# Timing of the residual-add events in the last down-projection step of each FFN pass, inside the event-sorted manual schedule

A Trainium2 kernel in Tile, reviewed for correctness before it was run.

## The reference

~~~python
import jax, jax.numpy as jnp
from jax import lax
import numpy as np
D_MODEL = 1024
BATCH = 1
SEQ = 2048
DEPTH = 1
DEC_BATCH = 1
DEC_SEQ = 64
PAST_LEN = 256
CHUNK = 64
Q_BLOCK = 128
MLA_HEADS = 8
MLA_NOPE = 64
MLA_ROPE = 32
MLA_QK = MLA_NOPE + MLA_ROPE
MLA_V = 64
MLA_Q_RANK = 384
MLA_KV_RANK = 256
ROPE_THETA = 10000.0
GLA_HEADS = 4
GLA_DK = 64
GLA_DV = 128
GLA_GATE_RANK = 16
GLA_TAU = 16.0
MIX_WIDTH = MLA_HEADS * MLA_V + GLA_HEADS * GLA_DV
FFN_DIM = 2816
CONV_W = 3
EPS = 1e-6
COL_SIZES = (MLA_Q_RANK, MLA_KV_RANK, MLA_ROPE, GLA_HEADS * GLA_DK, GLA_HEADS * GLA_DK,
             GLA_HEADS * GLA_DV, GLA_GATE_RANK, GLA_HEADS * GLA_DV)
IN_COLS = (MLA_Q_RANK + MLA_KV_RANK + MLA_ROPE + 2 * GLA_HEADS * GLA_DK
           + GLA_HEADS * GLA_DV + GLA_GATE_RANK + GLA_HEADS * GLA_DV)
kernel_name = 'hybrid_mla_gla_convffn_stream_step'
def _rms(x, g):
    xf = x.astype(jnp.float32)
    y = xf * lax.rsqrt(jnp.mean(xf * xf, axis=-1, keepdims=True) + EPS)
    return (y * g.astype(jnp.float32)).astype(x.dtype)
def _rope(x, pos):
    half = MLA_ROPE // 2
    inv = 1.0 / (ROPE_THETA ** (jnp.arange(half, dtype=jnp.float32) / half))
    ang = pos.astype(jnp.float32)[:, None] * inv[None, :]
    cos = jnp.cos(ang)[None, :, None, :]
    sin = jnp.sin(ang)[None, :, None, :]
    xr = x[..., MLA_NOPE:].astype(jnp.float32)
    x1, x2 = xr[..., :half], xr[..., half:]
    rot = jnp.concatenate([x1 * cos - x2 * sin, x2 * cos + x1 * sin], axis=-1).astype(x.dtype)
    return jnp.concatenate([x[..., :MLA_NOPE], rot], axis=-1)
def _split_cols(p):
    out, o = [], 0
    for n in COL_SIZES:
        out.append(p[..., o:o + n])
        o += n
    return out
def _adaln(c, w_ada, b_ada):
    return jnp.split(jax.nn.silu(c) @ w_ada + b_ada, 6, axis=-1)
def _modulate(x, g, shift, scale):
    return _rms(x, g) * (1.0 + scale[:, None, :]) + shift[:, None, :]
def _mla_queries(q_lat, pos, g_qa, w_uq, g_qn):
    B, L, _ = q_lat.shape
    q = (_rms(q_lat, g_qa) @ w_uq).reshape(B, L, MLA_HEADS, MLA_QK)
    return _rope(_rms(q, g_qn), pos)
def _mla_keys(ckv, kpe, pos, w_ukv, g_kn):
    B, L, _ = ckv.shape
    kv = (ckv @ w_ukv).reshape(B, L, MLA_HEADS, MLA_NOPE + MLA_V)
    k_nope, v = kv[..., :MLA_NOPE], kv[..., MLA_NOPE:]
    k_pe = jnp.broadcast_to(kpe[:, :, None, :], (B, L, MLA_HEADS, MLA_ROPE)).astype(k_nope.dtype)
    k = jnp.concatenate([k_nope, k_pe], axis=-1)
    return _rope(_rms(k, g_kn), pos), v
def _attend(q, k, v, q_pos, k_pos):
    s = jnp.einsum('bqhd,bkhd->bhqk', q, k, preferred_element_type=jnp.float32) * (MLA_QK ** -0.5)
    visible = (k_pos[None, :] // CHUNK) <= (q_pos[:, None] // CHUNK)
    s = jnp.where(visible[None, None], s, jnp.finfo(jnp.float32).min)
    p = jax.nn.softmax(s, axis=-1).astype(v.dtype)
    return jnp.einsum('bhqk,bkhd->bqhd', p, v)
def _gla_log_forget(g_lr, w_a2, b_a2):
    z = (g_lr @ w_a2 + b_a2).astype(jnp.float32)
    return jax.nn.log_sigmoid(z) / GLA_TAU
def _gla_chunk(q, k, v, lg, s0):
    q, k, v = (t.astype(jnp.float32) for t in (q, k, v))
    L = q.shape[2]
    b = jnp.cumsum(lg, axis=2)
    causal = jnp.tril(jnp.ones((L, L), dtype=bool))
    diff = b[:, :, :, None, :] - b[:, :, None, :, :]
    decay = jnp.exp(jnp.where(causal[None, None, :, :, None], diff, -jnp.inf))
    a = jnp.einsum('bhid,bhjd,bhijd->bhij', q, k, decay)
    o = (jnp.einsum('bhij,bhje->bhie', a, v)
         + jnp.einsum('bhid,bhde->bhie', q * jnp.exp(b), s0))
    b_last = b[:, :, -1, :]
    s = (jnp.exp(b_last)[..., None] * s0
         + jnp.einsum('bhjd,bhje->bhde', k * jnp.exp(b_last[:, :, None, :] - b), v))
    return o, s
def _conv_ffn(h, hist, p):
    L = h.shape[1]
    a, g = jnp.split(h @ p['w_up'], 2, axis=-1)
    a_ext = jnp.concatenate([hist.astype(a.dtype), a], axis=1)
    conv = p['b_conv']
    for j in range(CONV_W):
        conv = conv + p['w_conv'][j] * a_ext[:, j:j + L]
    y = (jax.nn.gelu(conv) * g) @ p['w_down']
    return y, a_ext[:, L:]
def _mixer_inputs(x, c, p):
    B, L, _ = x.shape
    mods = _adaln(c, p['w_ada'], p['b_ada'])
    h = _modulate(x, p['g_norm1'], mods[0], mods[1])
    q_lat, kv_lat, kpe, gq, gk, gv, g_lr, og = _split_cols(h @ p['w_in'])
    ckv = _rms(kv_lat, p['g_kva'])
    gla = (gq.reshape(B, L, GLA_HEADS, GLA_DK) * (GLA_DK ** -0.5),
           gk.reshape(B, L, GLA_HEADS, GLA_DK),
           gv.reshape(B, L, GLA_HEADS, GLA_DV),
           _gla_log_forget(g_lr, p['w_a2'], p['b_a2']).reshape(B, L, GLA_HEADS, GLA_DK))
    return mods, q_lat, ckv, kpe, gla, og
def _layer_out(x, o_mla, o_gla, og, mods, conv_hist, p):
    B, L, _ = x.shape
    o_gla = _rms(o_gla.astype(x.dtype), p['g_gla']) * jax.nn.silu(og.reshape(B, L, GLA_HEADS, GLA_DV))
    mixed = jnp.concatenate([o_mla.reshape(B, L, MLA_HEADS * MLA_V),
                             o_gla.reshape(B, L, GLA_HEADS * GLA_DV)], axis=-1) @ p['w_out']
    x = x + mods[2][:, None, :] * mixed
    h = _modulate(x, p['g_norm2'], mods[3], mods[4])
    f, new_hist = _conv_ffn(h, conv_hist, p)
    return x + mods[5][:, None, :] * f, new_hist
def _layer_prompt(x, c, p):
    B, L, _ = x.shape
    pos = jnp.arange(L, dtype=jnp.int32)
    mods, q_lat, ckv, kpe, (gq, gk, gv, lg), og = _mixer_inputs(x, c, p)
    q = _mla_queries(q_lat, pos, p['g_qa'], p['w_uq'], p['g_qn'])
    k, v = _mla_keys(ckv, kpe, pos, p['w_ukv'], p['g_kn'])
    nb = L // Q_BLOCK
    q_blocks = q.reshape(B, nb, Q_BLOCK, MLA_HEADS, MLA_QK).swapaxes(0, 1)
    pos_blocks = pos.reshape(nb, Q_BLOCK)
    o_mla = lax.map(lambda blk: _attend(blk[0], k, v, blk[1], pos), (q_blocks, pos_blocks))
    o_mla = o_mla.swapaxes(0, 1).reshape(B, L, MLA_HEADS, MLA_V)
    nc = L // CHUNK
    to_blocks = lambda t: t.reshape(B, nc, CHUNK, GLA_HEADS, t.shape[-1]).transpose(1, 0, 3, 2, 4)
    s0 = jnp.zeros((B, GLA_HEADS, GLA_DK, GLA_DV), jnp.float32)
    def step(s, blk):
        o_b, s_new = _gla_chunk(blk[0], blk[1], blk[2], blk[3], s)
        return s_new, o_b
    s_fin, o_gla = lax.scan(step, s0, (to_blocks(gq), to_blocks(gk), to_blocks(gv), to_blocks(lg)))
    o_gla = o_gla.transpose(1, 0, 3, 2, 4).reshape(B, L, GLA_HEADS, GLA_DV)
    hist0 = jnp.zeros((B, CONV_W - 1, FFN_DIM), x.dtype)
    y, new_hist = _layer_out(x, o_mla, o_gla, og, mods, hist0, p)
    return y, ckv, kpe, s_fin, new_hist
def _layer_sample(x, c, cache_ckv, cache_kpe, s_gla, conv_hist, p):
    B, T, _ = x.shape
    P = cache_ckv.shape[1]
    q_pos = P + jnp.arange(T, dtype=jnp.int32)
    k_pos = jnp.arange(P + T, dtype=jnp.int32)
    mods, q_lat, ckv, kpe, (gq, gk, gv, lg), og = _mixer_inputs(x, c, p)
    q = _mla_queries(q_lat, q_pos, p['g_qa'], p['w_uq'], p['g_qn'])
    ckv_all = jnp.concatenate([cache_ckv.astype(ckv.dtype), ckv], axis=1)
    kpe_all = jnp.concatenate([cache_kpe.astype(kpe.dtype), kpe], axis=1)
    k, v = _mla_keys(ckv_all, kpe_all, k_pos, p['w_ukv'], p['g_kn'])
    o_mla = _attend(q, k, v, q_pos, k_pos)
    hd = lambda t: t.transpose(0, 2, 1, 3)
    o_gla, s_new = _gla_chunk(hd(gq), hd(gk), hd(gv), hd(lg), s_gla.astype(jnp.float32))
    o_gla = o_gla.transpose(0, 2, 1, 3)
    y, new_hist = _layer_out(x, o_mla, o_gla, og, mods, conv_hist, p)
    return y, ckv, kpe, s_new, new_hist
def setup_inputs(seed: int = 0) -> dict:
    key = jax.random.key(seed)
    ks = list(jax.random.split(key, 32))
    def nrm(i, shape, s=1.0):
        return jax.random.normal(ks[i], shape, jnp.float32) * s
    def gain(i, n):
        return 1.0 + nrm(i, (DEPTH, n), 0.02)
    return {
        'x_prompt': nrm(0, (BATCH, SEQ, D_MODEL)),
        'x_sample': nrm(1, (DEC_BATCH, DEC_SEQ, D_MODEL)),
        'c_prompt': nrm(2, (BATCH, D_MODEL)),
        'c_sample': nrm(3, (DEC_BATCH, D_MODEL)),
        'cache_ckv': nrm(4, (DEPTH, DEC_BATCH, PAST_LEN, MLA_KV_RANK)),
        'cache_kpe': nrm(5, (DEPTH, DEC_BATCH, PAST_LEN, MLA_ROPE)),
        'state_gla': nrm(6, (DEPTH, DEC_BATCH, GLA_HEADS, GLA_DK, GLA_DV)),
        'state_ffn_conv': nrm(7, (DEPTH, DEC_BATCH, CONV_W - 1, FFN_DIM)),
        'w_ada': nrm(8, (DEPTH, D_MODEL, 6 * D_MODEL), 0.5 * D_MODEL ** -0.5),
        'b_ada': nrm(9, (DEPTH, 6 * D_MODEL), 0.02),
        'g_norm1': gain(10, D_MODEL),
        'w_in': nrm(11, (DEPTH, D_MODEL, IN_COLS), D_MODEL ** -0.5),
        'g_qa': gain(12, MLA_Q_RANK),
        'w_uq': nrm(13, (DEPTH, MLA_Q_RANK, MLA_HEADS * MLA_QK), MLA_Q_RANK ** -0.5),
        'g_qn': gain(14, MLA_QK),
        'g_kva': gain(15, MLA_KV_RANK),
        'w_ukv': nrm(16, (DEPTH, MLA_KV_RANK, MLA_HEADS * (MLA_NOPE + MLA_V)), MLA_KV_RANK ** -0.5),
        'g_kn': gain(17, MLA_QK),
        'w_a2': nrm(18, (DEPTH, GLA_GATE_RANK, GLA_HEADS * GLA_DK), GLA_GATE_RANK ** -0.5),
        'b_a2': nrm(19, (DEPTH, GLA_HEADS * GLA_DK), 0.1),
        'g_gla': gain(20, GLA_DV),
        'w_out': nrm(21, (DEPTH, MIX_WIDTH, D_MODEL), MIX_WIDTH ** -0.5),
        'g_norm2': gain(22, D_MODEL),
        'w_up': nrm(23, (DEPTH, D_MODEL, 2 * FFN_DIM), D_MODEL ** -0.5),
        'w_conv': nrm(24, (DEPTH, CONV_W, FFN_DIM), CONV_W ** -0.5),
        'b_conv': nrm(25, (DEPTH, FFN_DIM), 0.02),
        'w_down': nrm(26, (DEPTH, FFN_DIM, D_MODEL), FFN_DIM ** -0.5),
    }
def reference(x_prompt, x_sample, c_prompt, c_sample, cache_ckv, cache_kpe, state_gla, state_ffn_conv,
              w_ada, b_ada, g_norm1, w_in, g_qa, w_uq, g_qn, g_kva, w_ukv, g_kn, w_a2, b_a2, g_gla,
              w_out, g_norm2, w_up, w_conv, b_conv, w_down):
    yp, ys = x_prompt, x_sample
    ckv_p, kpe_p, gla_p, conv_p = [], [], [], []
    ckv_s, kpe_s, gla_s, conv_s = [], [], [], []
    for l in range(DEPTH):
        p = {'w_ada': w_ada[l], 'b_ada': b_ada[l], 'g_norm1': g_norm1[l], 'w_in': w_in[l],
             'g_qa': g_qa[l], 'w_uq': w_uq[l], 'g_qn': g_qn[l], 'g_kva': g_kva[l],
             'w_ukv': w_ukv[l], 'g_kn': g_kn[l], 'w_a2': w_a2[l], 'b_a2': b_a2[l],
             'g_gla': g_gla[l], 'w_out': w_out[l], 'g_norm2': g_norm2[l], 'w_up': w_up[l],
             'w_conv': w_conv[l], 'b_conv': b_conv[l], 'w_down': w_down[l]}
        yp, a, b, s, h = _layer_prompt(yp, c_prompt, p)
        ckv_p.append(a); kpe_p.append(b); gla_p.append(s); conv_p.append(h)
        ys, a, b, s, h = _layer_sample(ys, c_sample, cache_ckv[l], cache_kpe[l], state_gla[l],
                                       state_ffn_conv[l], p)
        ckv_s.append(a); kpe_s.append(b); gla_s.append(s); conv_s.append(h)
    return (yp, ys, jnp.stack(ckv_p), jnp.stack(kpe_p), jnp.stack(gla_p), jnp.stack(conv_p),
            jnp.stack(ckv_s), jnp.stack(kpe_s), jnp.stack(gla_s), jnp.stack(conv_s))
_drawn_inputs = setup_inputs
def setup_inputs(seed=0):
    import zlib
    import numpy as np
    out = dict(_drawn_inputs(seed))
    spreads = {}
    factors = {'cache_ckv': 3.493,
     'cache_kpe': 6.719,
     'g_qa': 8.0,
     'w_uq': 3.264,
     'g_qn': 8.0,
     'g_kva': 3.025,
     'g_kn': 8.0,
     'g_gla': 8.0,
     'g_norm2': 2.818,
     'b_conv': 8.0}
    for name, (base, spread) in spreads.items():
        noise = np.random.default_rng([zlib.crc32(name.encode()), seed]).standard_normal(out[name].shape)
        drawn = base * np.exp(spread * noise) if base else spread * noise
        out[name] = __import__('jax').numpy.asarray(drawn.astype(out[name].dtype))
    for name, factor in factors.items():
        out[name] = (out[name] * factor).astype(out[name].dtype)
    return out
~~~

## The kernel before

This version deadlocked:

~~~text
DeadlockException: Deadlock detected!
Tile fst_29021 (needed by I-29022, InstDMACopy from kernel.py::1043) is waiting for a slot of tag 'fst' (without tag= or offset=, a tile's tag is its name) of pool 'fw' (bufs=4); all of that tag's slots are held by fst_28721, fst_28753, fst_28831, fst_28985.
Tile xs_28970 (needed by I-28971, InstDMACopy from kernel.py::1295) is waiting for a slot of tag 'xs' (without tag= or offset=, a tile's tag is its name) of pool 'fw' (bufs=2); all of that tag's slots are held by xs_28952, xs_28964.
If the tiles on a line above must be live at the same time, raise bufs= for their tag or give some of them another tag.
  line 1387, in kernel: nc = _build(arrays)
  line 1369, in _build: with tile.TileContext(nc, schedule_with_timeline_sim=True) as tc:
~~~

Parts that the change does not touch are left out, as marked.

~~~python
from contextlib import ExitStack
import numpy as np
import concourse.bacc as _bacc
import concourse.bass as bass
import concourse.tile as tile
from concourse import mybir
from concourse._compat import with_exitstack
from concourse.bass_utils import run_bass_kernel_spmd as _run
F32 = mybir.dt.float32
F32R = mybir.dt.float32r
BF16 = mybir.dt.bfloat16
U8 = mybir.dt.uint8
AF = mybir.ActivationFunctionType
ALU = mybir.AluOpType
AX = mybir.AxisListType
PSUM = bass.MemoryType.PSUM
DRAM = bass.MemoryType.DRAM
P = 128
D = 1024
KD = D // P
SEQ = 2048
SMP = 64
PAST = 256
NT = SEQ // P
TOK = SEQ + SMP
KEYS = SEQ + PAST + SMP
NKT = 19
HM = 8
NOPE = 64
ROPE = 32
QK = NOPE + ROPE
QR = 384
KVR = 256
GH = 4
GDK = 64
GDV = 128
GR = 16
FF = 2816
NF = FF // P
EPS = 1e-6
SCALE = QK ** -0.5
C_KV = QR
C_GQ = QR + KVR + ROPE
C_GV = C_GQ + 512
C_LR = C_GV + 512
IN_COLS = C_LR + GR + 512
LEVELS = (64, 32, 16, 8, 4, 2, 1)
AHEAD = 2
TAIL = 'hhhsshss'
PASSES = ((0, 4, True), (4, 6, False), (10, 6, False))
HW = 384
PRODUCTS = ((1, 0), (6, 5), (2, 1), (5, 4), (3, 3), (7, 6), (4, 7))
# ... lines 53 to 62 left out
):
    nc = tc.nc
    V, S, G, T, Q = nc.vector, nc.scalar, nc.gpsimd, nc.tensor, nc.sync
    cst = ctx.enter_context(tc.tile_pool(name="cst", bufs=1))
    dr = ctx.enter_context(tc.tile_pool(name="dr", bufs=1, space=DRAM))
    ps = ctx.enter_context(tc.tile_pool(name="ps", bufs=8, space=PSUM))
    sm = ctx.enter_context(tc.tile_pool(name="sm", bufs=4))
    def bank():
        return ps.tile([P, 512], F32, tag="bank", name="bank")
    def const(shape, name, dt=F32):
        return cst.tile(shape, dt, tag=name, name=name)
# ... lines 74 to 83 left out
    def rsqrt(dst, src, scale, bias, n, w):
        m = sm.tile([P, w], F32, tag=f"ms{w}", name="ms")
# ... lines 86 to 91 left out
    hT_d = [dr.tile([P, KD, P if t < NT else SMP], F32, tag=f"hTd{t}", name=f"hT_d{t}") for t in range(NT + 1)]
    qT_d = dr.tile([HM, QK, TOK], F32, tag="qTd", name="qT_d")
    kT_d = dr.tile([HM, QK, KEYS], F32, tag="kTd", name="kT_d")
    v_d = dr.tile([HM, P, NKT, 64], F32, tag="vd", name="v_d")
    mix_d = [dr.tile([512 if g < 4 else SMP, D], F32, tag=f"mixd{g}", name=f"mix_d{g}") for g in range(5)]
    x1_d = dr.tile([TOK, D], F32, tag="x1d", name="x1_d")
    comb_d = [dr.tile([P, 8, 4, 64], F32, tag=f"combd{t}", name=f"comb_d{t}") for t in range(4, NT)]
    gate_d = dr.tile([2, 2, D], F32, tag="gated", name="gate_d")
# ... lines 100 to 102 left out
    rows = [c_0.enter_context(tc.tile_pool(name="r0", bufs=1)).tile([16, P], F32, tag="rows0", name="rows0")]
# ... lines 104 to 127 left out
    def gains(pool):
        rows.append(pool.tile([21, P], F32, tag="rows1", name="rows1", bufs=1))
# ... lines 130 to 144 left out
    def ada_bias(pool, ci):
        bb = pool.tile([2, 512], F32, tag="ada_b", name="ada_b", bufs=2)
        Q.dma_start(bb, b_ada[:, ci * 512:(ci + 1) * 512].partition_broadcast(2))
        return bb
    def ada_w(pool, ci, k, bufs):
        w = pool.tile([P, 512], F32, tag="wst", name="ada_w", bufs=bufs)
        Q.dma_start(w, w_ada[k * P:(k + 1) * P, ci * 512:(ci + 1) * 512])
        return w
    def ada_rows(pool, ci, po, bb):
        mod, half = divmod(ci, 2)
        row = pool.tile([2, 512], F32, tag="ada_r", name="ada_r", bufs=2)
# ... lines 156 to 190 left out
    def stage(pool):
        return pool.tile([P, D], F32, tag="wst", name="wst", bufs=10)
    def ada_later(pool, cis):
        for ci in cis:
            bb = ada_bias(pool, ci)
            acc_ = [pool.tile([P, 512], F32, tag=f"ada_acc{s}", name=f"ada_acc{s}") for s in range(2)]
# ... lines 197 to 207 left out
            for s in range(2):
                parts = [pool.tile([P, 512], F32R, tag="wst", name=f"ada_p{i}", bufs=4) for i in range(2)]
# ... lines 210 to 218 left out
    def norm_rows(pool, x, n, bufs=1):
        junk = pool.tile([P, D], BF16, tag="junk", name="junk", bufs=1)
        ss = sm.tile([P, 1], F32, tag="ss", name="ss")
        S.activation(junk[:n], x[:n], AF.Square, accum_out=ss[:n])
        r = sm.tile([P, 1], F32, tag="r", name="r")
        rsqrt(r[:n], ss[:n], 1.0 / D, EPS, n, 1)
        xn = pool.tile([P, D], F32, tag="xn", name="xn", bufs=bufs)
# ... lines 226 to 241 left out
    G_COLS = ((1024, 272), (0, 512), (512, 512), (1296, 256))
    w_g = {}
    def alloc_wg(pool, c, ks):
        w = G_COLS[c][1]
        for i in range(2):
            t_ = pool.tile([P, len(ks), w], F32R, tag=f"w_g{c}_{ks[0]}_{i}", name=f"w_g{c}_{ks[0]}_{i}")
            for j, k in enumerate(ks):
                w_g[c, k, i] = t_[:, j]
    def load_wg(pool, c, k, bufs):
        c0, w = G_COLS[c]
        s = pool.tile([P, 512], F32, tag="wst", name="wst", bufs=bufs)
# ... lines 253 to 256 left out
    def gla_tile(t, n, seq, src, pos0, tok0):
        hT = wh.tile([P, KD, P], F32, tag="hT", name="hT")
        Q.dma_start(hT[:, :, :n], hT_d[t])
        hs = [wh.tile([P, KD, P], F32R, tag=f"hs{i}", name=f"hs{i}", bufs=2) for i in range(2)]
# ... lines 261 to 273 left out
        lr = wh.tile([P, GR], F32, tag="lr", name="lr")
        S.copy(lr[:n], plr[:n, :GR])
        og = b_.get("wk", wh).tile([P, 512], F32, tag="og", name="og")
# ... lines 277 to 292 left out
        qk = wk.tile([P, 512], F32, tag="qk", name="qk")
        S.activation(qk[:n, :256], pr[1][:n, :256], AF.Copy, scale=GDK ** -0.5)
        S.copy(qk[:n, 256:], pr[1][:n, 256:])
        az = wk.tile([P, 256], F32, tag="az", name="az")
# ... lines 297 to 299 left out
        lg = wk.tile([P, 256], F32, tag="lg", name="lg")
        V.scalar_tensor_tensor(lg[:n], pz[:n, :256], 0.0, az[:n], op0=ALU.min, op1=ALU.subtract)
        lgs = [wk.tile([P, 256], F32R, tag=f"lgs{i}", name=f"lgs{i}") for i in range(2)]
        split(lgs[0][:n], lgs[1][:n], lg[:n])
        dp = wk.tile([P, 256], F32, tag="lg", name="dp")
        G.tensor_tensor(dp[:n], qk[:n, :256], qk[:n, 256:], op=ALU.mult)
        yield "qk1"
        v = wk.tile([P, 512], F32, tag="v", name="v", bufs=2)
# ... lines 308 to 320 left out
        qkT = wk.tile([P, 4, P], F32, tag="qkT", name="qkT")
        V.tensor_copy(qkT[:, :, :n], pt[:, :4 * n].rearrange("p (j t) -> p j t", t=n))
        diag = sm.tile([P, GH], F32, tag="diag", name="diag")
# ... lines 324 to 352 left out
        sg = wk.tile([P, 512], F32, tag="sg", name="sg")
# ... lines 354 to 379 left out
        kl = wk.tile([P, 2 * P], F32, tag="kl", name="kl")
# ... lines 381 to 396 left out
        sq = wk.tile([P, GH, GDV], F32, tag="sqo", name="sqo")
# ... lines 398 to 400 left out
        so = sm.tile([P, GH], F32, tag="so", name="so")
        V.tensor_reduce(so[:n], sq[:n], axis=AX.X, op=ALU.add)
        ro = sm.tile([P, GH], F32, tag="ro", name="ro")
        rsqrt(ro[:n], so[:n], 1.0 / GDV, EPS, n, GH)
        om = wk.tile([P, GH, GDV], F32, tag="om", name="om", bufs=2)
# ... lines 406 to 411 left out
    def gate_constants():
        wa = wh.tile([GR + 1, 256], F32, tag="wa", name="wa")
        Q.dma_start(wa[:GR], w_a2)
        Q.dma_start(wa[GR:], b_a2)
        lrT = [wh.tile([GR + 1, P], F32, tag=f"lrT{i}", name=f"lrT{i}") for i in range(2)]
# ... lines 417 to 419 left out
    def gla_constants(pool, stage_pool):
        sums = pool.tile([P, 9, P], F32R, tag="sums", name="sums")
        masks = pool.tile([P, 8, P], U8, tag="masks", name="masks")
        ggla = pool.tile([P, GDV], F32, tag="ggla", name="ggla")
        Q.dma_start(ggla, g_gla.partition_broadcast(P))
        for dst, src, w in ((sums, c_sums, 3), (masks, c_masks, 4)):
            for l in range(0, dst.shape[1], w):
                s = stage_pool.tile([P, 512], F32, tag="wst", name="wst", bufs=4)
# ... lines 428 to 431 left out
    with ExitStack() as c1:
        w1 = c1.enter_context(tc.tile_pool(name="w1", bufs=1))
        st = c1.enter_context(tc.tile_pool(name="st1", bufs=2))
        wk = c1.enter_context(tc.tile_pool(name="wk1", bufs=1))
        c_u = c1.enter_context(ExitStack())
        wu = c_u.enter_context(tc.tile_pool(name="wu", bufs=1))
        w_q = [wu.tile([P, 3, HM * QK], F32R, tag=f"w_q{i}", name=f"w_q{i}") for i in range(2)]
        w_kv = [wu.tile([P, 2, 1024], F32R, tag=f"w_kv{i}", name=f"w_kv{i}") for i in range(2)]
        c_m = c1.enter_context(ExitStack())
        wm = c_m.enter_context(tc.tile_pool(name="wm", bufs=1))
        w_m = [wm.tile([P, KD, C_GQ], F32R, tag=f"w_m{i}", name=f"w_m{i}") for i in range(2)]
        gkva = w1.tile([P, KVR], F32, tag="gkva", name="gkva")
        grope = [w1.tile([P, 64], F32, tag=f"grope{i}", name=f"grope{i}") for i in range(2)]
        def rope(dst, src, tab, n, h):
            bc = lambda a, w: a.unsqueeze(1).to_broadcast([n, h, w])
            t1 = wk.tile([P, h, 32], F32, tag=f"ro1_{h}", name="ro1")
            t2 = wk.tile([P, h, 32], F32, tag=f"ro2_{h}", name="ro2")
# ... lines 449 to 452 left out
        def heads_T(src, n, dst_dram, tok0, scale):
            o = wk.tile([QK, HM, P], F32, tag="headT", name="headT", bufs=1)
# ... lines 455 to 464 left out
        def rope_table(pos0, n):
            tab = wk.tile([P, 64], F32, tag="tab", name="tab", bufs=4)
            Q.dma_start(tab[:n], c_rope[pos0:pos0 + n])
            return tab
        def keys(ckv, kpe, n, tab, kt):
            jk = wk.tile([P, 32], F32, tag="jk", name="jk")
            skp = sm.tile([P, 1], F32, tag="skp", name="skp")
            S.activation(jk[:n], kpe[:n], AF.Square, accum_out=skp[:n])
            kr = wk.tile([P, 1, 32], F32, tag="kr", name="kr", bufs=2)
            tk = wk.tile([P, 64], F32, tag="tk", name="tk", bufs=2)
            V.tensor_tensor(tk[:n], tab[:n], grope[1][:n], op=ALU.mult)
            rope(kr[:n], kpe[:n].unsqueeze(1), tk, n, 1)
            cT = [wk.tile([P, 2, P], F32R, tag=f"cT{i}", name=f"cT{i}") for i in range(2)]
# ... lines 478 to 489 left out
            sk = sm.tile([P, HM], F32, tag="sk", name="sk")
            vs = wk.tile([P, HM, 64], F32, tag="vs", name="vs", bufs=2)
            for c in range(2):
                v4 = po[c][:n].rearrange("p (h e) -> p h e", e=P)
                sq = wk.tile([P, 4, NOPE], F32, tag="sqk", name="sqk")
# ... lines 495 to 497 left out
            rk = sm.tile([P, HM], F32, tag="rk", name="rk")
# ... lines 499 to 503 left out
            ks = wk.tile([P, HM, QK], F32, tag="ks", name="ks")
# ... lines 505 to 513 left out
        def mla_tile(t, n, seq, src, pos0, tok0):
            x = wk.tile([P, D], F32, tag="x", name="x", bufs=2)
# ... lines 516 to 519 left out
            hT = wk.tile([P, KD, P], F32, tag="hT", name="hT")
            modulate_T(xn, n, 0, seq, hT)
            Q.dma_start(hT_d[t], hT[:, :, :n])
            hs = [wk.tile([P, KD, P], F32R, tag=f"hs{i}", name=f"hs{i}", bufs=2) for i in range(2)]
# ... lines 524 to 531 left out
            jq = wk.tile([P, QR], BF16, tag="jq", name="jq")
            ssq = sm.tile([P, 1], F32, tag="ssq", name="ssq")
            S.activation(jq[:n], pa[:n, :QR], AF.Square, accum_out=ssq[:n])
            rq = sm.tile([P, 1], F32, tag="rq", name="rq")
            rsqrt(rq[:n], ssq[:n], 1.0 / QR, EPS, n, 1)
            jc = wk.tile([P, KVR], BF16, tag="jc", name="jc")
            ssc = sm.tile([P, 1], F32, tag="ssc", name="ssc")
            S.activation(jc[:n], pb[:n, :KVR], AF.Square, accum_out=ssc[:n])
            rc = sm.tile([P, 1], F32, tag="rc", name="rc")
            rsqrt(rc[:n], ssc[:n], 1.0 / KVR, EPS, n, 1)
            ql = wk.tile([P, QR], F32, tag="ql", name="ql")
            V.tensor_scalar(ql[:n], pa[:n, :QR], rq[:n], None, op0=ALU.mult)
            ckv = wk.tile([P, KVR], F32, tag="ckv", name="ckv", bufs=2)
            V.scalar_tensor_tensor(ckv[:n], pb[:n, :KVR], rc[:n], gkva[:n], op0=ALU.mult, op1=ALU.mult)
            kpe = wk.tile([P, ROPE], F32, tag="kpe", name="kpe", bufs=2)
# ... lines 547 to 550 left out
            tq = wk.tile([P, 64], F32, tag="tq", name="tq", bufs=2)
            V.tensor_tensor(tq[:n], tab[:n], grope[0][:n], op=ALU.mult)
            yield "lat"
            qT = [wk.tile([P, 3, P], F32R, tag=f"qT{i}", name=f"qT{i}") for i in range(2)]
# ... lines 555 to 568 left out
            sh = sm.tile([P, HM], F32, tag="sh", name="sh")
            for c in range(2):
                sq = wk.tile([P, 4, QK], F32, tag="sqq", name="sqq")
                S.activation(sq[:n], pq[c][:n, :384].rearrange("p (h e) -> p h e", e=QK), AF.Square)
                V.tensor_reduce(sh[:n, c * 4:c * 4 + 4], sq[:n], axis=AX.X, op=ALU.add)
            rh = sm.tile([P, HM], F32, tag="rh", name="rh")
            rsqrt(rh[:n], sh[:n], 1.0 / QK, EPS, n, HM)
            qs = wk.tile([P, HM, QK], F32, tag="qs", name="qs")
# ... lines 577 to 585 left out
        def past(j):
            ckv = wk.tile([P, KVR], F32, tag="ckv", name="ckv", bufs=2)
            kpe = wk.tile([P, ROPE], F32, tag="kpe", name="kpe", bufs=2)
# ... lines 589 to 594 left out
        with tc.tile_pool(name="st0", bufs=2, side="right") as st0:
# ... lines 596 to 642 left out
        w2 = c_g.enter_context(tc.tile_pool(name="w2", bufs=1, side="right"))
# ... lines 644 to 646 left out
        for t in range(len(tiles) + 2):
            at = lambda i: gens[i] if 0 <= i < len(tiles) else iter(())
            step = lambda x_: next(x_, None)
            if t != 1:
                step(at(t))
            if t == NT:
                c_m.close()
                wh = c_g.enter_context(tc.tile_pool(name="wh", bufs=1, side="right"))
# ... lines 655 to 664 left out
            if t == NT + 1:
                c_u.close()
                w2x = c_g.enter_context(tc.tile_pool(name="w2x", bufs=1, side="right"))
# ... lines 668 to 681 left out
    def after_projections():
        nonlocal wr
        wr = c_r.enter_context(tc.tile_pool(name="wr", bufs=2, side="right"))
        for i in range(2):
            kk0.append(wr.tile([QK + 4, KEYS], F32R, tag=f"kk0_{i}", name=f"kk0_{i}", bufs=1))
            qq0.append(wr.tile([QK + 4, 512], F32R, tag=f"qq0_{i}", name=f"qq0_{i}", bufs=1))
        hide = []
        for i in range(2):
            hide.append(wr.tile([QK + 4, 512], F32, tag="qkst", name="hide", bufs=2))
# ... lines 691 to 702 left out
    def load_head(h):
        kk = [kk0[h % 2], wr.tile([QK, KEYS], F32R, tag="kk1", name="kk1")]
        sv = wr.tile([P, NKT, 64], F32, tag="vst", name="vst", bufs=1)
        vv = wr.tile([P, NKT, P], F32R, tag="vv", name="vv")
# ... lines 707 to 709 left out
        for c0 in range(0, KEYS, 512):
            w = min(512, KEYS - c0)
            s = wr.tile([QK, 512], F32, tag="qkst", name="qkst", bufs=2)
# ... lines 713 to 719 left out
    def load_q(h, tok0, w):
        s = wr.tile([QK, 512], F32, tag="qkst", name="qkst", bufs=2)
        Q.dma_start(s[:, :w], qT_d[h, :, tok0:tok0 + w])
        qq = [qq0[0], wr.tile([QK, 512], F32R, tag="qq1", name="qq1")]
# ... lines 724 to 726 left out
    SKEW = 2
    NPR = 16
    exps, ready, alive = [], [], [0]
    def unit(h, kk, vv, tok0, nq, qn, key0, widths, masked):
# ... lines 731 to 733 left out
        ls = sm.tile([P, 4, 5], F32, tag="ls", name="ls")
        box = {}
        qq = head0.pop() if len(head0) == 2 else load_q(h, tok0, nq * qn)
        def scores(i, c):
            w = widths[i]
# ... lines 739 to 741 left out
            if c == 0:
                box["mx", i] = sm.tile([P, 5], F32, tag="mx", name="mx")
# ... lines 744 to 759 left out
            def expo(j):
                a, b = cuts[j], cuts[j + 1]
                pr = wk.tile([P, 512], F32, tag="pr", name="pr", bufs=NPR)
# ... lines 763 to 767 left out
        def turn(j):
# ... lines 769 to 775 left out
            pp = [wk.tile([P, 512], F32R, tag=f"pp{i}", name=f"pp{i}", bufs=3) for i in range(2)]
# ... lines 777 to 793 left out
        def close():
            oT = wk.tile([P, 512], F32, tag="oT", name="oT", bufs=1)
            S.copy(oT[:, :nq * qn], box["o"][:, :nq * qn])
            l = sm.tile([P, 4], F32, tag="l", name="l")
            V.tensor_reduce(l[:qn, :nq], ls[:qn, :nq, :nch], axis=AX.X, op=ALU.add)
            rl = sm.tile([P, 4], F32, tag="rl", name="rl")
            V.reciprocal(rl[:qn, :nq], l[:qn, :nq])
            box["c"] = oT, rl
        def finish():
# ... lines 803 to 806 left out
            ob = wk.tile([P, 4, 64], F32, tag="ob", name="ob")
# ... lines 808 to 820 left out
    def stream_scores():
# ... lines 822 to 824 left out
        for u, spec in enumerate(units):
# ... lines 826 to 831 left out
            if u % 5 == 2:
                s = wk.tile([P, D], F32, tag="wst", name="wst", bufs=1)
                Q.dma_start(s, w_out[h * P:(h + 1) * P])
                split(*w_o[h], s, lo_eng=G)
            if u + 1 < len(units):
                h1 = units[u + 1][0]
                nxt_ = unit(h1, *heads[h1], *units[u + 1][1:])
            for j, f in enumerate(sc):
# ... lines 840 to 843 left out
                if n_sc % 4 == 0:
                    next(more_, None)
                if j == len(sc) - 1:
                    exps[-1] = lambda f=exps[-1], v=(spec, va): (f(), ready.append(v))
                yield (spec[2] * spec[3] * max(spec[5])) / len(sc) / 512 / P * 0.64
        while exps:
            exps.pop(0)()
            yield 0.0
    def stream_values():
        late = []
        while True:
# ... lines 855 to 861 left out
            open_[0] = True
            cost = spec[2] * spec[3] * max(spec[5]) / len(va) / 512 / P * 0.86
            for f in va:
                f()
# ... lines 866 to 876 left out
    with ExitStack() as c2:
        wx = c2.enter_context(tc.tile_pool(name="wx", bufs=1))
        att = [wx.tile([P, GH, P], F32, tag=f"att{i}", name=f"att{i}") for i in range(3)]
        st_p = wx.tile([P, 2, GDV], F32, tag="st_p", name="st_p")
        st_s = wx.tile([P, 2, GDV], F32, tag="st_s", name="st_s")
        e = wx.tile([P, 2, 9, P], F32, tag="e", name="e")
        ke = wx.tile([P, 2, 7, P], F32, tag="ke", name="ke")
        kl7 = wx.tile([P, 2, P], F32, tag="kl7", name="kl7")
        qe = wx.tile([P, 7, 2, 2, 64], F32, tag="qe", name="qe")
        q0 = wx.tile([P, 2, P], F32, tag="q0", name="q0")
        wk = c2.enter_context(tc.tile_pool(name="wk2", bufs=1))
# ... lines 888 to 898 left out
        ada = ada_later(wk, range(4, 12))
        for t in range(len(tiles) + 1):
            g = gens[t] if t < len(tiles) else iter(())
            prev = gens[t - 1] if t else iter(())
            nxt = gens[t + 1] if t + 1 < len(tiles) else iter(())
            step = lambda x_: next(x_, None)
            fill = lambda: None
            if t:
                step(g)
                step(g)
            if t == len(tiles):
                fill = lambda: step(tail.pop(0)) if tail else None
            step(prev)
# ... lines 912 to 942 left out
    w3 = c4.enter_context(tc.tile_pool(name="w3", bufs=1))
    w_o = [[w3.tile([P, D], F32R, tag=f"w_o{i}_{k}", name=f"w_o{i}_{k}") for i in range(2)] for k in range(KD)]
    gt, wk4, h2 = {}, None, {}
    def out_tile(t, n, seq, src, pos0, tok0):
        mx = w3.tile([P, D], F32, tag="mx", name="mx", bufs=1)
# ... lines 948 to 952 left out
        x = wk.tile([P, D], F32, tag="x", name="x", bufs=1)
        Q.dma_start(x[:n], src)
        mT = [wk.tile([P, KD, P], F32R, tag=f"mT{i}", name=f"mT{i}", bufs=2) for i in range(2)]
# ... lines 956 to 969 left out
        x1 = wk.tile([P, D], F32, tag="x1", name="x1", bufs=1)
# ... lines 971 to 978 left out
        comb = wk.tile([P, 8, 4, 64], F32, tag="comb", name="comb", bufs=1)
# ... lines 980 to 1007 left out
    with ExitStack() as c3:
        wk = c3.enter_context(tc.tile_pool(name="wk3", bufs=2))
        LEAD = 12.0
# ... lines 1011 to 1028 left out
    hp = c5.enter_context(tc.tile_pool(name="hp", bufs=1, side="right"))
    def moving(m):
        h2[m] = [hp.tile([P, 4, HW], F32R, tag=f"h2_{m}_{i}", name=f"h2_{m}_{i}") for i in range(2)]
    for m, s in PRODUCTS:
        moving(m)
    def gate_rows(pool, g, s, tag):
        o = pool.tile([P, D], F32, tag=tag, name="gate", bufs=1)
# ... lines 1036 to 1040 left out
    def load_rows(f):
        s = fw.tile([P, D], F32, tag="fst", name="fst", bufs=4)
        Q.dma_start(s, w_down[f * P:(f + 1) * P])
        return s
    def load_cols(c0):
        s = fw.tile([P, KD, P], F32, tag="fst", name="fst", bufs=4)
        Q.dma_start(s, w_up[:, c0:c0 + P].rearrange("(k p) f -> p k f", p=P))
        return s
    def two(tag, shape=(P, 4, P), bufs=1):
        return [fw.tile(list(shape), F32R, tag=f"{tag}{i}", name=f"{tag}{i}", bufs=bufs) for i in range(2)]
    def block_sum(raw, n):
        a11, a12, a21, a22 = raw["a"][:, :4], raw["a"][:, 4:], raw["g"][:, :4], raw["g"][:, 4:]
        raw[n] = s = fw.tile([P, 4, P], F32, tag="sraw", name="sraw", bufs=4)
# ... lines 1054 to 1059 left out
    def ffn_start():
        nonlocal fw, fcol, hist
        c4.close()
        fw = c7.enter_context(tc.tile_pool(name="fw", bufs=1))
        fcol = fw.tile([P, 4, NF], F32, tag="fcol", name="fcol")
        hist = fw.tile([P, 2, NF], F32, tag="hist", name="hist")
        fr = fw.tile([4 * NF, P], F32, tag="sraw", name="fr", bufs=4)
        Q.dma_start(fr[:3 * NF], w_conv.rearrange("j (f p) -> (j f) p", p=P))
        Q.dma_start(fr[3 * NF:], b_conv.rearrange("j (f p) -> (j f) p", p=P))
        fh = fw.tile([4 * NF, P], F32, tag="sraw", name="fh", bufs=4)
# ... lines 1070 to 1075 left out
    with ExitStack() as c6:
        wk = wk4 = c6.enter_context(tc.tile_pool(name="wk4", bufs=2, side="right"))
        next(outs[0])
        for t in range(len(tiles) + 1):
            g = outs[t] if t < len(tiles) else iter(())
            prev = outs[t - 1] if t else iter(())
            nxt = outs[t + 1] if t + 1 < len(tiles) else iter(())
            next(nxt, None)
            next(g, None)
            if t == 0:
                next(g)
            if t == len(tiles) - 1:
                start = ffn_start()
                next(start)
# ... lines 1090 to 1093 left out
            next(nxt, None)
            if t == len(tiles):
                run(start)
                w_f = {}
# ... lines 1098 to 1101 left out
    with ExitStack() as c8:
        wk = c8.enter_context(tc.tile_pool(name="wk5", bufs=1))
        halo = wk.tile([P, NF, 2], F32, tag="halo", name="halo")
        cout = [wk.tile([P, 2, NF], F32, tag=f"cout{s}", name=f"cout{s}") for s in range(2)]
        acc = []
        steps = [(p, f) for p in range(len(PASSES)) for f in range(NF)]
        events = []
        def at(t, fn, *args):
            events.append((t, len(events), fn, args))
        def parts(a, y, off, nt, smp):
            np_, hp_ = nt * P, nt * 64
# ... lines 1113 to 1119 left out
        def slot(n, base, w, raw, raw_next, behind):
            p, f = steps[n]
            t0, nt, smp = PASSES[p]
            cols_ = nt * 64 + (32 if smp else 0)
# ... lines 1124 to 1143 left out
                    elif n == 0:
                        t += 1.0
                else:
                    at(t, product, x, 0, *where[x])
                    t = end[x] = t + mm
            after = t
            behind.clear()
            def keep(name, b):
                o[name] = wk.tile([P, HW], F32, tag=name, name=name)
                S.copy(o[name][:, :cols_], o[b][:, :cols_])
            def add_bank(b):
                V.tensor_tensor(o["m1"][:, :cols_], o["m1"][:, :cols_], o[b][:, :cols_], op=ALU.add)
            def sum_kept(a, b):
                G.tensor_tensor(o[a][:, :cols_], o[a][:, :cols_], o[b][:, :cols_], op=ALU.add)
            def border():
                a = o["a"] = wk.tile([P, 772], F32, tag="a_sb", name="a_sb")
                if t0 == 0:
                    V.memset(a[:, 0:2], 0.0)
                else:
                    V.tensor_copy(a[:, 0:2], halo[:, f, :])
                if smp:
                    V.tensor_copy(a[:, nt * P + 2:nt * P + 4], hist[:, :, f])
            def first_half():
                for s, v in parts(o["a"], 0, 2, nt, smp):
                    S.copy(v, cols3(o["b1"], s))
            def second_half():
                for s, v in parts(o["a"], 1, 2, nt, smp):
                    V.tensor_tensor(v, cols3(o["m1"], s), cols3(o["b5"], s), op=ALU.add)
            def border_out():
                e = nt * P
                V.tensor_copy(halo[:, f, :] if t0 + nt < NT else cout[0][:, :, f], o["a"][:, e:e + 2])
                if smp:
                    V.tensor_copy(cout[1][:, :, f], o["a"][:, tot:tot + 2])
            col = lambda j: fcol[:, j, f:f + 1]
            def tap0():
                o["cv"] = wk.tile([P, 768], F32, tag="cv", name="cv")
                S.activation(o["cv"][:, :tot], o["a"][:, :tot], AF.Identity, scale=col(0), bias=col(3))
            def tap(j):
                v = o["cv"][:, :tot]
                V.scalar_tensor_tensor(v, o["a"][:, j:j + tot], col(j), v, op0=ALU.mult, op1=ALU.add)
            def gelu():
                S.activation(o["cv"][:, :tot], o["cv"][:, :tot], AF.Gelu_apprx_tanh)
            def gated(y, name, eng):
                for s, v in parts(o["cv"], y, 0, nt, smp):
                    eng.tensor_tensor(v, v, cols3(o[name], s), op=ALU.mult)
            def u_hi():
                o["u"] = [wk.tile([P, 768], F32R, tag=f"u{i}", name=f"u{i}") for i in range(2)]
                S.copy(o["u"][0][:, :tot], o["cv"][:, :tot])
            def lo(out, src, eng):
                eng.tensor_tensor(out[1], src, out[0].bitcast(F32), op=ALU.subtract)
            def u_lo():
                u = o["u"]
                V.tensor_tensor(u[1][:, :tot], o["cv"][:, :tot], u[0][:, :tot].bitcast(F32), op=ALU.subtract)
            at(base + .5, border)
            at(end[1] + .1, keep, "m1", "b1")
            at(end[6] + .1, add_bank, "b6")
            at(end[2] + .1, first_half)
            at(end[5] + .1, keep, "m5", "b5")
            at(end[3] + .1, second_half)
            at(end[3] + .9, tap0)
            at(end[3] + .95, border_out)
            at(end[3] + 2.7, tap, 1)
            at(end[3] + 3.7, tap, 2)
            at(end[3] + 4.8, gelu)
            at(end[7] + .1, keep, "m7", "b7")
            at(end[7] + .6, sum_kept, "m7", "m1")
            at(end[7] + 1.7, sum_kept, "m5", "m7")
            at(max(end[7] + 2.8, end[3] + 5.7), gated, 1, "m5", G)
            at(end[4] + .1, add_bank, "b7")
            at(end[4] + .65, gated, 0, "m1", V)
            at(after + .1, u_hi)
            at(after + 1.3, u_lo)
            def rows():
                o["sd"] = load_rows(f)
            def rows_hi():
                o["wd"] = two("wd", (P, D))
                S.copy(o["wd"][0], o["sd"])
            at(base + 2, rows)
            at(after + 1.0, rows_hi)
            at(after + 2.5, lambda: lo(o["wd"], o["sd"], V))
            if raw is not None:
                for i, m in enumerate((5, 6)):
                    at(base + .5 + 1.3 * i, block_sum, raw, m)
                for i, m in enumerate((7, 3)):
                    at(end[6] + 2.1 + 1.3 * i, block_sum, raw, m)
                def hi(m):
                    w_next[m] = two(f"wu{m}_")
                    S.copy(w_next[m][0], block(raw, m))
                delay = {1: .6, 6: .2, 2: .6, 5: .6, 3: 1.8, 7: 2.1, 4: .2}
                for m, _ in PRODUCTS:
                    g = m in (3, 5, 6, 7)
                    late = {7: max(end[7] + 3.7, end[3] + 6.6), 4: after + 3.7}.get(m, end[m] + delay[m] + .6)
                    at(end[m] + delay[m], hi, m)
                    at(late, lambda m=m, g=g: lo(w_next[m], block(raw, m), G if g else V))
            if raw_next is not None:
                g_ = (f + 2) % NF
                def load_next(k):
                    raw_next[k] = load_cols(g_ * P + (FF if k == "g" else 0))
                at(end[2] + 2.5, load_next, "a")
                at(after - 1, load_next, "g")
            if f == NF - 1 and p + 1 < len(PASSES):
                for m, s in PRODUCTS:
                    pieces = []
                    def fetch(i, s=s, pieces=pieces):
                        x = fw.tile([P, 2, 4, 64], F32, tag="h2st", name="h2st", bufs=4)
                        for j in range(2):
                            Q.dma_start(x[:, j], comb_d[PASSES[p + 1][0] - 4 + i + j][:, s])
                        pieces.append(x)
                    view = lambda a, i: a[:, :, i * 64:i * 64 + P].rearrange("p k (t c) -> p k t c", c=64)
                    def piece_hi(i, m=m, pieces=pieces):
                        if i == 0:
                            moving(m)
                        S.copy(view(h2[m][0], i), pieces[i // 2].rearrange("p t k c -> p k t c"))
                    def piece_lo(i, m=m, pieces=pieces):
                        (G if i == 4 else V).tensor_tensor(
                            view(h2[m][1], i), pieces[i // 2].rearrange("p t k c -> p k t c"),
                            view(h2[m][0], i).bitcast(F32), op=ALU.subtract)
                    for i in range(0, 6, 2):
                        at(end[m] - 4 + i / 2, fetch, i)
                        at(end[m] + 1.2 + i / 2, piece_hi, i)
                        at(end[m] + 2 + i / 2, piece_lo, i)
            def down_tile(i, t):
                rows_ = P if i < nt else SMP
                c0 = i * P if i < nt else nt * P + 2
                def products():
                    if f == 0 and i == 0:
                        acc.clear()
                        acc.extend(wk.tile([P, D], F32, tag=f"acc{j}", name=f"acc{j}") for j in range(nt + smp))
                    o["po", i] = po = [bank(), bank()]
                    for a, b in ((0, 0), (0, 1), (1, 0)):
                        for c in range(2):
                            T.matmul(po[c][:rows_], o["u"][a][:, c0:c0 + rows_],
                                     o["wd"][b][:, c * 512:(c + 1) * 512], start=a + b == 0, stop=a == 1)
                def add():
                    o["acc", i] = acc[i]
                    for c in range(2):
                        cc = slice(c * 512, (c + 1) * 512)
                        x, y = acc[i][:rows_, cc], o["po", i][c][:rows_]
                        if f == 0:
                            S.copy(x, y)
                        else:
                            V.tensor_tensor(x, x, y, op=ALU.add)
                at(t, products)
                t += 6 * .232
                at(t + .1, add)
                if f == NF - 1:
                    tile_ = t0 + i if i < nt else NT
                    def residual(c):
                        if c == 0 and i in (0, nt):
                            g2[:] = [gate_rows(fw, 1, int(i == nt), "gate")]
                        o["xs", i, c] = x = fw.tile([P, 512], F32, tag="xs", name="xs", bufs=2)
                        Q.dma_start(x[:rows_], x1_d[tile_ * P:tile_ * P + rows_, c * 512:(c + 1) * 512])
                    def gate_():
                        a = o["acc", i][:rows_]
                        (V if by_v else G).tensor_tensor(a, a, g2[0][:rows_], op=ALU.mult)
                    def finish_(c):
                        cc = slice(c * 512, (c + 1) * 512)
                        a = o["acc", i][:rows_, cc]
                        V.tensor_tensor(a, a, o["xs", i, c][:rows_], op=ALU.add)
                        Q.dma_start((y_sample if i == nt else y_prompt[tile_ * P:tile_ * P + rows_])[:, cc], a)
                    by_v = n + 1 == len(steps) or i % 2
                    for c in range(2):
                        at(t - 1.5 + c * .5, residual, c)
                        at(t + (2.5 if by_v else 4) + c * .1, finish_, c)
                    at(t + 1.4, gate_)
                return t
            return after, w_next, [lambda t, i=i: down_tile(i, t) for i in range(nt + smp)]
        base, behind = 0.0, []
        for n in range(len(steps)):
            raw = raws[n + 1] if n + 1 < len(steps) else None
            raws.append({})
            base, w_f, behind = slot(n, base, w_f, raw, raws[n + 2] if n + 2 < len(steps) else None, behind)
        def conv_state():
            for s, dst in ((0, conv_prompt), (1, conv_sample)):
                pt = bank()
                T.transpose(pt[:2 * NF, :P], cout[s].rearrange("p j f -> p (j f)"), ident)
                ob = wk.tile([P, 768], F32, tag="cv", name="ob")
                V.tensor_copy(ob[:2 * NF, :P], pt[:2 * NF, :P])
                Q.dma_start(dst.rearrange("j (f p) -> (j f) p", p=P), ob[:2 * NF, :P])
        base += 1.0
        for i, d in enumerate(behind):
            if i == 2:
                at(base + .01, conv_state)
            base = d(base)
        c8.enter_context(tc.manual_schedule(engines={
            mybir.EngineType.PE, mybir.EngineType.Activation, mybir.EngineType.DVE, mybir.EngineType.Pool}))
        for _, _, fn, args in sorted(events, key=lambda e: e[:2]):
            fn(*args)
    c7.close()
    c5.close()
def _constants():
    ident = np.eye(P, dtype=np.float32)
    fold = np.concatenate([np.eye(64, dtype=np.float32)] * 2, 0)
    inv = (np.float32(1.0) / (np.float32(10000.0) ** (np.arange(16, dtype=np.float32) / np.float32(16)))).astype(np.float32)
    ang = np.arange(SEQ, dtype=np.float32)[:, None] * inv[None, :]
    c, s = np.cos(ang), np.sin(ang)
    rope = np.concatenate([c, c, -s, s], 1).astype(np.float32)
    u = np.arange(P)[:, None]
    c = np.arange(P)[None, :]
    sums = np.zeros((P, 9, P), np.float32)
    masks = np.zeros((P, 8, P), np.float32)
    sums[:, 0] = u <= c
    sums[:, 8] = u > c
    for l, h in enumerate(LEVELS):
        blk, first = c // (2 * h), (c % (2 * h)) < h
        ref = blk * 2 * h + h - 1
        sums[:, 1 + l] = np.where(first, (u > c) & (u <= ref), (u > ref) & (u <= c))
        masks[:, l] = (u // (2 * h) == blk) & ((u % (2 * h)) < h) & ~first
    masks[:, 7] = u == c
    hide = np.zeros((2, 4, 512), np.float32)
    for i in range(4):
        hide[0, i, i * P + 64:i * P + P] = -1.0e30
        hide[1, i, i * P:i * P + 64] = 1.0
    return {"c_ident": ident, "c_fold": fold, "c_rope": rope, "c_sums": sums, "c_masks": masks, "c_hide": hide}
OUTS = {
    "y_prompt": (SEQ, D), "y_sample": (SMP, D), "ckv_prompt": (SEQ, KVR), "kpe_prompt": (SEQ, ROPE),
    "gla_prompt": (GH, GDK, GDV), "conv_prompt": (2, FF), "ckv_sample": (SMP, KVR), "kpe_sample": (SMP, ROPE),
    "gla_sample": (GH, GDK, GDV), "conv_sample": (2, FF),
}
def _build(arrays):
    nc = _bacc.Bacc("TRN2", target_bir_lowering=False, num_devices=1)
    aps = {n: nc.dram_tensor(n, a.shape, mybir.dt.from_np(a.dtype), kind="ExternalInput").ap()
           for n, a in arrays.items()}
    for n, s in OUTS.items():
        aps[n] = nc.dram_tensor(n, s, F32, kind="ExternalOutput").ap()
    with tile.TileContext(nc, schedule_with_timeline_sim=True) as tc:
        kernel_body(tc, **aps)
    nc.finalize()
    return nc
def _arrays(inputs):
    out = {}
    for n, a in inputs.items():
        a = np.ascontiguousarray(np.asarray(a))
        if n in ("c_prompt", "c_sample") or (a.ndim == 2 and n not in ("c_prompt", "c_sample")):
            out[n] = a
        elif n in ("cache_ckv", "cache_kpe", "state_gla", "state_ffn_conv"):
            out[n] = a[0, 0]
        else:
            out[n] = a[0]
    out.update(_constants())
    return out
def kernel(**inputs):
    arrays = _arrays(inputs)
    nc = _build(arrays)
    res = _run(nc, [arrays], core_ids=[0]).results[0]
    lead = {"y_prompt": 1, "y_sample": 1}
    return tuple(np.asarray(res[n]).reshape((1,) * lead.get(n, 2) + OUTS[n]) for n in OUTS)
~~~

## The change

The FFN tail is written as timed events that are sorted and traced, and PE, Activation, DVE and Pool then run in exactly that order. On the last `f` of a pass each down tile is gated, gets its residual half by half through two `xs` buffers, and is stored. In a non-final pass the gate multiply alternates between Pool and DVE. The edit gives every tile of a non-final pass the same `finish_` offset of 4, and keeps 2.5 for the final pass, so that the residual adds retire in the order in which their buffers are filled.

~~~diff
--- before.py
+++ after.py
@@ -1303,9 +1303,9 @@
                         Q.dma_start((y_sample if i == nt else y_prompt[tile_ * P:tile_ * P + rows_])[:, cc], a)
                     by_v = n + 1 == len(steps) or i % 2
                     for c in range(2):
                         at(t - 1.5 + c * .5, residual, c)
-                        at(t + (2.5 if by_v else 4) + c * .1, finish_, c)
+                        at(t + (2.5 if n + 1 == len(steps) else 4) + c * .1, finish_, c)
                     at(t + 1.4, gate_)
                 return t
             return after, w_next, [lambda t, i=i: down_tile(i, t) for i in range(nt + smp)]
         base, behind = 0.0, []
~~~

## The check

The check is the build for the chip, then a run in the instruction-level simulator with its race detector on. The run must end, and the outputs must be finite and agree with the reference within bounds. The ways it can end:

A. it passes
B. a data race: two accesses to the same memory (SBUF, PSUM or DRAM) that nothing orders, a PSUM bank conflict among them
C. a semaphore race: a wait that different increments can meet, or an increment or clear that is not ordered with a wait and can change what the wait sees
D. deadlock or hang: instructions wait on each other for ever, whether the build finds the cycle, the simulator stops, or the run times out
E. NaN or inf turns up in an output or on the way
F. wrong values: finite, but they differ from the reference by more than the check allows
G. a read of memory that was never written or still holds another tile's data, or an access out of bounds
H. the build refuses the kernel: no space, an operand or instruction that the hardware rules do not allow, or a check of the builder such as low-precision accumulation
I. the chip stops the program with an error

## The review, before the run

**The reported cycle.** Let T be a down tile's end; tiles placed back to back differ by 6 × .232 = 1.392. Before, an even tile finished at T+4 and an odd tile placed back to back behind it at T+1.392+2.5 = T+3.892. DVE order therefore put `finish_(i+1)` ahead of `finish_(i)`. Both `xs` slots belonged to tile i, so `xs(i+1,0)` could never load. The stuck `fst` tile comes from `load_rows` and waits on DVE's later `lo(o["wd"], ...)`, so it is a consequence. Now the finishes are T+4, T+4.1, T+5.392 and so on. Each `xs` slot is freed before its next tile is needed. This cycle is closed.

**Other slots.**
- `fst` (4): `rows` waits for the previous `wd` low part at `after + 2.5`. Its own first use is a slot later. Safe.
- `acc{j}` (1): last touched by a finish and its store; rewritten one slot later at `f == 0`. Safe.
- Moving a gate between DVE and Pool leaves its dependencies unchanged, and Tile derives the semaphores.
- PSUM: `po` takes two fresh banks, and each group has `start=a + b == 0`. Safe.
- Final pass: finishes at T+2.5 with 1.392 spacing are monotone. Safe.

**The drain after the last slot.** This deserves the least trust, and scheduling had not got there before. Trace order is time order: `sorted(events, key=lambda e: e[:2])`. A read therefore has a producer only if the write's event is earlier.

Every slot registers these events:
- `u_hi` at after+.1
- `rows_hi` at after+1.0
- `u_lo` at after+1.3
- the `wd` low part at after+2.5

In an ordinary slot the down tiles follow several products of the next slot, well past after+2.5.

After the last slot, `base` equals `after`, then comes `base += 1.0`, and `base = d(base)` puts `products` of tile 0 at after+1.0. The tie with `rows_hi` is settled by registration number, so `rows_hi` goes first. Those matmuls take `((0, 0), (0, 1), (1, 0))`:
- `o["wd"][1]` is read at after+1.0, but written at after+2.5.
- `o["u"][1]` is read at after+1.0, but written at after+1.3.
- Tile 1's products, at after+2.392, still precede the write of `o["wd"][1]`.

These are new tiles with no earlier write, in single-buffer tags whose bytes belonged to the previous step. Tile sees a read followed by a write, so it orders the writer after the matmul. PE order is fixed, so nothing can move the matmul later. The simulator should refuse the read. If the builder insists on a first write for the slot, it stops there instead.

**Gate selection in pass 0.** `residual(0)` of the sample tile replaces `g2[:]` at T_4 − 1.5. `gate_` of tile 3 reads `g2[0]` at T_3 + 1.4. If tiles 3 and 4 are adjacent, the replacement comes at T_3 − .108. Prompt rows 384 to 511 would then be multiplied by the sample's gate. The placement loop is not shown. The identifier gaps in the deadlock message fit three adjacent tiles at the end of a six-tile slot, so two adjacent at the end of a five-tile slot is likely. That is a finite wrong value, seen only at the final comparison, so it would come second.

**Numerics, shapes.** The edit changes no operand, dtype or slice. The high and low products are unchanged.

Chances: A 0.10, B 0.02, C 0.01, D 0.10, E 0.04, F 0.15, G 0.52, H 0.05, I 0.01.

Forecast: G.

## The result

The version read memory that it had not written, or went out of bounds.

~~~text
RuntimeError: Attempt to read data for sbuf tensor wd1_33594 (id: 5313) accessed memory that's potentially conflicting with
  - wd1_33424 (line 1050, id: 5302)
~~~

## The repair

A later version passed the same check. Against the failing version:

~~~diff
--- before.py
+++ after.py
@@ -1285,23 +1285,24 @@
                             V.tensor_tensor(x, x, y, op=ALU.add)
                 at(t, products)
                 t += 6 * .232
                 at(t + .1, add)
                 if f == NF - 1:
                     tile_ = t0 + i if i < nt else NT
                     def residual(c):
                         if c == 0 and i in (0, nt):
                             g2[:] = [gate_rows(fw, 1, int(i == nt), "gate")]
+                        o["gate", i] = g2[0]
                         o["xs", i, c] = x = fw.tile([P, 512], F32, tag="xs", name="xs", bufs=2)
                         Q.dma_start(x[:rows_], x1_d[tile_ * P:tile_ * P + rows_, c * 512:(c + 1) * 512])
                     def gate_():
                         a = o["acc", i][:rows_]
-                        (V if by_v else G).tensor_tensor(a, a, g2[0][:rows_], op=ALU.mult)
+                        (V if by_v else G).tensor_tensor(a, a, o["gate", i][:rows_], op=ALU.mult)
                     def finish_(c):
                         cc = slice(c * 512, (c + 1) * 512)
                         a = o["acc", i][:rows_, cc]
                         V.tensor_tensor(a, a, o["xs", i, c][:rows_], op=ALU.add)
                         Q.dma_start((y_sample if i == nt else y_prompt[tile_ * P:tile_ * P + rows_])[:, cc], a)
                     by_v = n + 1 == len(steps) or i % 2
                     for c in range(2):
                         at(t - 1.5 + c * .5, residual, c)
                         at(t + (2.5 if n + 1 == len(steps) else 4) + c * .1, finish_, c)
@@ -1314,19 +1315,19 @@
             raws.append({})
             base, w_f, behind = slot(n, base, w_f, raw, raws[n + 2] if n + 2 < len(steps) else None, behind)
         def conv_state():
             for s, dst in ((0, conv_prompt), (1, conv_sample)):
                 pt = bank()
                 T.transpose(pt[:2 * NF, :P], cout[s].rearrange("p j f -> p (j f)"), ident)
                 ob = wk.tile([P, 768], F32, tag="cv", name="ob")
                 V.tensor_copy(ob[:2 * NF, :P], pt[:2 * NF, :P])
                 Q.dma_start(dst.rearrange("j (f p) -> (j f) p", p=P), ob[:2 * NF, :P])
-        base += 1.0
+        base += 4.0
         for i, d in enumerate(behind):
             if i == 2:
                 at(base + .01, conv_state)
             base = d(base)
         c8.enter_context(tc.manual_schedule(engines={
             mybir.EngineType.PE, mybir.EngineType.Activation, mybir.EngineType.DVE, mybir.EngineType.Pool}))
         for _, _, fn, args in sorted(events, key=lambda e: e[:2]):
             fn(*args)
     c7.close()
~~~

## Which parts matter

Each of these was run through the same check:

- only the part of the repair at lines 1294 to 1294 (from `o["xs", i, c] = x = fw.tile([P, 512], F32, tag="xs", name="xs", bufs=2`) of the failing version: read memory that it had not written, or went out of bounds, as before
- only the part of the repair at lines 1323 to 1323 (from `base += 1.0`) of the failing version: gave wrong values ("output 0 (1, 2048, 1024): relative error 2.369e-01 (under 2e-2 is asked for); farthest at (0, 469, 824): -5.4868268966674805 for 18.61011505126953 / output 1 (1, 64, 1024): relative error 4.113e-06 (under 2e-2 is asked for); farthest at (0, 52, 355): -5.457176208496094 for -5.457065105438232 / output 2 (1, 1, 2048, 256): relative error 4.638e-07 (under 2e-2 is asked for); farthest at (0, 0, 1704, 1): 6.331635475158691 for 6.33164644241333")
- the repair without its part at lines 1298 to 1298 (from `(V if by_v else G).tensor_tensor(a, a, g2[0][:rows_], op=ALU.mult)`) of the failing version: gave wrong values ("output 0 (1, 2048, 1024): relative error 2.369e-01 (under 2e-2 is asked for); farthest at (0, 469, 824): -5.4868268966674805 for 18.61011505126953 / output 1 (1, 64, 1024): relative error 4.113e-06 (under 2e-2 is asked for); farthest at (0, 52, 355): -5.457176208496094 for -5.457065105438232 / output 2 (1, 1, 2048, 256): relative error 4.638e-07 (under 2e-2 is asked for); farthest at (0, 0, 1704, 1): 6.331635475158691 for 6.33164644241333")
- the repair without its part at lines 1323 to 1323 (from `base += 1.0`) of the failing version: read memory that it had not written, or went out of bounds, as before

## Why

**The fault.** The last step's down tiles start before the operands they read have been written. `slot` returns `after`, so `base` equals the last slot's `after`. Then `base += 1.0` runs, and the first `base = d(base)` registers `products` at after+1.0.

The same slot registers its operand writes at these times:
- `at(after + .1, u_hi)`
- `at(after + 1.0, rows_hi)`
- `at(after + 1.3, u_lo)`
- `at(after + 2.5, lambda: lo(o["wd"], o["sd"], V))`

Events are traced in the order of `sorted(events, key=lambda e: e[:2])`. At after+1.0 there is a tie; `rows_hi` was registered earlier, so it goes first. `products` then issues the pairs `((0, 0), (0, 1), (1, 0))`. Pair (0, 0) has both operands. Pair (0, 1) reads `o["wd"][1]`, which is written only at after+2.5. Tile 1's products, at after+1.0+1.392 = after+2.392, are early as well.

**The message.** Line 1050 is the body of `two`, which makes the `wd0` and `wd1` tiles with `bufs=1`. A read of `wd1_33594` met memory belonging to another tile of that tag, `wd1_33424`. That is what a read of a new tile before its first write looks like: the single slot still belongs to the earlier tile. It also fits pair (0, 1) being the first bad pair. Pair (1, 0) of tile 0 reads `o["u"][1]` 0.3 too early, but the run stopped before showing that.

The edited `finish_` offset did not create this. The drain lines are unchanged, and the earlier version deadlocked while being scheduled, so the read never executed. The new offset does remove that deadlock: the build finished, and the repair keeps the line.

**What removes it.** Line 1323, `base += 4.0`, puts the first products at after+4.0, past after+1.3 and after+2.5. The runs decide this. With that line alone the refusal is gone; the repair without it is refused as before. It is a cure, since each of the `u` and `wd` writes listed above now comes before its reads in trace order.

**A second fault, hidden behind the first.** With only line 1323 the kernel gave wrong values. `g2` is one shared list. `residual(0)` replaces `g2[:]` for the sample tile at T_4−1.5, while `gate_` of tile 3 reads `g2[0]` at T_3+1.4. The order is wrong whenever T_4−T_3 is under 2.9. Tiles end at least 1.392 apart, and adjacent ones exactly that, which puts the replacement at T_3−.108.

In pass 0, tile 3 is prompt rows 384 to 511. The farthest error was at row 469, and the sample output agreed to 4.113e-06. That fits prompt rows multiplied by the sample's gate.

The repair stores `o["gate", i] = g2[0]` when the tile's residual is traced (line 1294) and reads that in `gate_` (line 1298). Without the reading part the same wrong values returned. Storing without line 1323 left the refusal in place. So these two lines cure the wrong values and have nothing to do with the reported message.

**Not settled.** Which step each `wd1` number belongs to is not counted out. The placement of tiles inside an ordinary slot is not shown. A smaller step than 4.0 that still clears after+2.5 might do; not run.

## On a chip

By the code's order, yes: PE would multiply by whatever the `wd1` bytes hold, probably the previous step's low part, so some rows of the last pass would get a wrong low-order correction term without any error. This rests on the code alone; the size of the error is not shown, and it could lie under the check's bound.

## The review in hindsight

The forecast was right, and so was the cause. The deciding step was comparing the times of the writes with the time at which the drain starts: "`o["wd"][1]` is read at after+1.0, but written at after+2.5." It came from following `base` out of the last slot instead of stopping at the edited line once the deadlock was explained. The tile named in the message is the one the review listed first.

The second suspicion, tile 3 of pass 0 taking the sample's gate, was also real. The run with line 1323 alone put the farthest error at row 469, inside the predicted 384 to 511, and the review correctly ranked it behind the refused read.

One small limit: the statement that ordinary slots place down tiles "well past after+2.5" rested on code not printed. The run with line 1323 alone, where the refusal disappeared, shows that no ordinary slot's read was refused; it does not show by how much the down tiles clear after+2.5.

## What to carry to other kernels

When events are sorted by time and traced in that order, compare the time of every read with the time of the write it needs, and do this separately for the drain after the last trip, where the spacing of the steady loop is gone. A change that clears a deadlock can let code run that had not run before, so review that code too. A shared mutable holder read by a later event should be captured per consumer, at a time before the replacement, when the event order can put its replacement first.
